# A change to a kernel

A Trainium2 kernel in Tile. Each change is traced through the code before it is run; then its result is given, and at the end why.

## The inputs

From the reference program:

~~~python
D_MODEL = 1024
BATCH = 1
SEQ = 512
DEPTH = 1
SSM_GROUP_CH = 16
SSM_WIDTH = D_MODEL // 2
SSM_GROUPS = SSM_WIDTH // SSM_GROUP_CH
SSM_STATE = 64
DT_MIN = 1e-3
DT_MAX = 1e-1
GMLP_WIDTH = D_MODEL // 2
GMLP_HEADS = 8
GMLP_HEAD_DIM = GMLP_WIDTH // GMLP_HEADS
CHUNK = 128
PROJ_WIDTH = SSM_WIDTH + 2 * GMLP_WIDTH + 2 * D_MODEL
N_EXPERTS = 32
TOP_K = 4
D_EXPERT = D_MODEL
SWIGLU_LIMIT = 7.0
SWIGLU_ALPHA = 1.702
ROUTE_BLOCK = 128
N_MOD = 6
EPS = 1e-6
kernel_name = 'hybrid_s5_gmlp_moe_block'
_first_inputs = setup_inputs
_narrow_inputs = setup_inputs
~~~

The reference program's inputs, by name, type and shape:

~~~text
x: float32 [1, 512, 1024]
c: float32 [1, 1024]
ada_w: float32 [1, 1024, 6144]
ada_b: float32 [1, 6144]
norm1_g: float32 [1, 1024]
w_in: float32 [1, 1024, 3584]
ssm_a_re: float32 [1, 32, 64]
ssm_a_im: float32 [1, 32, 64]
ssm_log_dt: float32 [1, 32]
ssm_b_re: float32 [1, 32, 64, 16]
ssm_b_im: float32 [1, 32, 64, 16]
ssm_c_re: float32 [1, 32, 16, 64]
ssm_c_im: float32 [1, 32, 16, 64]
ssm_d: float32 [1, 512]
ssm_glu_w: float32 [1, 512, 512]
ssm_glu_b: float32 [1, 512]
w_branch_a: float32 [1, 512, 1024]
gmlp_ln_g: float32 [1, 512]
gmlp_ln_b: float32 [1, 512]
gmlp_ws: float32 [1, 8, 128, 128]
gmlp_bs: float32 [1, 8, 128]
w_branch_b: float32 [1, 512, 1024]
w_out: float32 [1, 1024, 1024]
norm2_g: float32 [1, 1024]
router_w: float32 [1, 1024, 32]
router_b: float32 [1, 32]
moe_w_in: float32 [1, 32, 1024, 2048]
moe_b_in: float32 [1, 32, 2048]
moe_w_out: float32 [1, 32, 1024, 1024]
moe_b_out: float32 [1, 32, 1024]
final_g: float32 [1024]
~~~

## The kernel

This version passes the check below. Parts that the changes do not touch are left out, as marked.

~~~python
import math
from contextlib import ExitStack, nullcontext
import concourse.bass as bass
import concourse.tile as tile
from concourse import mybir
from concourse.bass import ds
from concourse._compat import with_exitstack
F32 = mybir.dt.float32
F32R = mybir.dt.float32r
BF16 = mybir.dt.bfloat16
I32 = mybir.dt.int32
U32 = mybir.dt.uint32
AF = mybir.ActivationFunctionType
OP = mybir.AluOpType
MAGIC = 12582912.0
TWO_PI_A = 6.28125
TWO_PI_B = 0.0019350051879882812
TWO_PI_C = 2.0 * math.pi - TWO_PI_A - TWO_PI_B
INV_TWO_PI = 1.0 / (2.0 * math.pi)
LN2_A = 0.693359375
LN2_B = math.log(2.0) - LN2_A
EPS = 1e-6
RSQRT_MAGIC = 1597463007.0
S, D = 512, 1024
NE, TOPK, DE = 32, 4, 1024
SLOT = 32
NBMAX = S // SLOT
LIMIT, ALPHA = 7.0, 1.702
def dap(src, offset, dims):
    return bass.AP(tensor=src.tensor, offset=src.offset + offset, ap=dims)
@with_exitstack
def tile_hybrid_block(ctx: ExitStack, tc: tile.TileContext, x, c, ada_w, ada_b, norm1_g, w_in,
# ... lines 33 to 38 left out
    PS = bass.MemoryType.PSUM
    const = ctx.enter_context(tc.tile_pool(name="const", bufs=1))
    big = ctx.enter_context(tc.tile_pool(name="big", bufs=nh))
    dram = ctx.enter_context(tc.tile_pool(name="dram", bufs=1, space=bass.MemoryType.DRAM))
    front = ExitStack()
    sm = front.enter_context(tc.tile_pool(name="sm", bufs=1))
    sst = ExitStack()
    ssm = sst.enter_context(tc.tile_pool(name="ssm", bufs=1, side="right"))
    wst = ExitStack()
    wsp = wst.enter_context(tc.tile_pool(name="wsp", bufs=3))
    psg = front.enter_context(tc.tile_pool(name="psg", bufs=4, space=PS))
    psm = front.enter_context(tc.tile_pool(name="psm", bufs=4, space=PS))
    def H(shape, dt=F32, name="h"):
        return big.tile(shape, dt, tag="H", name=name)
    def G():
        return psg.tile([128, 512], F32, tag="g", name="g")
    def M():
        return psm.tile([128, 512], F32, tag="m", name="m")
    def dump(name, ap):
        if dbg is not None and name in dbg:
            gp.dma_start(dbg[name], ap)
    jp = sm.tile([128, 128], I32, name="jp")
    gp.iota(jp, pattern=[[1, 128]], base=0, channel_multiplier=-1)
    ident = const.tile([128, 128], F32, name="ident")
    v.tensor_scalar(ident, jp, 0.0, None, op0=OP.is_equal)
    halfpi = const.tile([128, 1], F32, name="halfpi")
    v.memset(halfpi, math.pi / 2)
    iota_c = sm.tile([128, 128], F32, name="iota_c")
    gp.iota(iota_c, pattern=[[1, 128]], base=0, channel_multiplier=0,
            allow_small_or_imprecise_dtypes=True)
    ET = mybir.EngineType
    ordered = tc.manual_schedule(engines={ET.PE, ET.DVE, ET.Activation, ET.Pool})
    ordered.__enter__()
    sy = nc.sync
    rt, sml = ssm.tile([128, 128], F32, name="rt"), ssm.tile([128, 34], F32, name="sml")
    rows, cR = sm.tile([64, 128], F32, name="rows"), sm.tile([8, 128], F32, name="cR")
    v.memset(rt, 0.0)
    v.memset(rows, 0.0)
    sy.dma_start(sml[64:80, 0:2], dap(ssm_log_dt, 0, [[2, 16], [1, 2]]))
    sy.dma_start(rt[0:16, :], dap(ssm_a_re, 0, [[128, 16], [1, 128]]))
    sy.dma_start(rt[16:32, :], dap(ssm_a_im, 0, [[128, 16], [1, 128]]))
    sy.dma_start(cR, dap(c, 0, [[128, 8], [1, 128]]))
    gp.dma_start(sml[96:112, 2:34], dap(ssm_d, 0, [[32, 16], [1, 32]]))
# ... lines 82 to 85 left out
    def quarter_rows(src, offset):
        t = wsp.tile([128, 256], F32, tag="rb", bufs=3, name="rb")
        gp.dma_start(t, dap(src, offset, [[256, 4], [0, 32], [1, 256]]))
        return t
    def ada_load(vec):
        t = []
        for kk in range(4):
            w = H([128, 2, 1024], name="adaw")
            sy.dma_start(w, dap(ada_w, 2 * kk * 128 * 6144 + vec * 1024,
                                [[6144, 128], [128 * 6144, 2], [1, 1024]]))
            t.append(w)
        return t
    def wload(src, width, k0, col, n=4):
        w = H([128, 4, 512], name="wraw")
        for k in range(0, 4, n):
            sy.dma_start(w[:, k:k + n],
                         dap(src, (k0 + k) * 128 * width + col, [[width, 128], [128 * width, n], [1, 512]]))
        return w
    def wloads(src, width, K, col):
        return [wload(src, width, k0, col) for k0 in range(0, K, 4)]
    xt = []
    for i in range(2):
        t = H([128, 2, 1024], name="xt")
        for j in range(2):
            sy.dma_start(t[:, j], dap(x, (2 * i + j) * 128 * 1024, [[1024, 128], [1, 1024]]))
        xt.append(t)
    ada_h = {}
    raw_in = {0: []}
# ... lines 114 to 116 left out
    for half in range(2):
        for vec in (1, 0):
            ada_h[vec, half] = wloads(ada_w, 6144, 8, 1024 * vec + 512 * half)
        raw_in[0].append(wload(w_in, 3584, 4 * half, 0, 2))
        if half == 0:
            sy.dma_start(bre, dap(ssm_b_re, 0, [[16, 128], [2048, 16], [1, 16]]))
            sy.dma_start(bim, dap(ssm_b_im, 0, [[16, 128], [2048, 16], [1, 16]]))
    cdup = H([128, 2, 4, 2, 64], name="cdup")
    for a, src in ((0, ssm_c_re), (1, ssm_c_im)):
        for h in range(2):
            sy.dma_start(cdup[:, a, :, h, :], dap(src, 0, [[64, 128], [8192, 4], [1, 64]]))
    v.tensor_copy(rt[64:80, :].rearrange("p (a b) -> p a b", a=2),
                  sml[64:80, 0:2].unsqueeze(2).to_broadcast([16, 2, 64]))
    v.tensor_copy(rt[96:112, :].rearrange("p (a b) -> p a b", a=4),
                  sml[96:112, 2:34].unsqueeze(1).to_broadcast([16, 4, 32]))
    def rsqrt_steps(dst, ms, pool, n):
        t = pool.tile([128, n], F32, tag="rs_t", bufs=2, name="rs_t")
        u = pool.tile([128, n], F32, tag="rs_u", bufs=2, name="rs_u")
        yield v.tensor_scalar(t, ms, EPS, None, op0=OP.add)
        yield v.tensor_scalar(dst.bitcast(I32), t.bitcast(I32), -0.5, RSQRT_MAGIC, op0=OP.mult, op1=OP.add)
        for _ in range(3):
            yield v.tensor_mul(u, dst, dst)
            yield v.tensor_mul(u, u, t)
            yield v.tensor_scalar(u, u, -0.5, 1.5, op0=OP.mult, op1=OP.add)
            yield v.tensor_mul(dst, dst, u)
    def rsqrt_of(dst, ms, pool, n):
        for _ in rsqrt_steps(dst, ms, pool, n):
            pass
    def split(dst_hi, dst_lo, src, lo=v):
        sc.activation(dst_hi, src, AF.Copy)
        lo.tensor_sub(dst_lo, src, dst_hi)
    later = []
    class Later:
        def __init__(self, engine):
            self.engine = engine
        def __getattr__(self, op):
            return lambda *a, **k: later.append(lambda: getattr(self.engine, op)(*a, **k))
    lv, ls = Later(v), Later(sc)
    def later_run(n):
        for f in later[:n]:
            f()
        del later[:n]
    def tt(shape, name):
        return ssm.tile([128] + list(shape), F32, name=name)
    rps = M()
    pe.transpose(rps[:, 0:128], rt, ident)
    cols = tt([128], "cols")
    v.tensor_copy(cols, rps[:, 0:128])
    cps = M()
    pe.transpose(cps[:, 0:8], cR, ident[0:8, 0:8])
    cT = sm.tile([128, 8], F32, name="cT")
    sc.activation(cT, cps[:, 0:8], AF.Silu)
    vecs = sm.tile([128, 36], F32, name="vecs")
    b0_c, b1_c, g1_c = vecs[:, 0:8], vecs[:, 8:16], vecs[:, 16:24]
    glu_bc, bs_c = vecs[:, 24:28], vecs[:, 28:36]
    are, aim = cols[:, 0:16], cols[:, 16:32]
# ... lines 173 to 187 left out
    ki = ssm.tile([128, 16], I32, name="ki")
# ... lines 189 to 194 left out
    def reduce_angle(dst, src, kt):
        lv.tensor_scalar(kt, src, INV_TWO_PI, MAGIC, op0=OP.mult, op1=OP.add)
        lv.tensor_scalar(kt, kt, MAGIC, None, op0=OP.subtract)
        lv.scalar_tensor_tensor(dst, kt, -TWO_PI_A, src, op0=OP.mult, op1=OP.add)
        lv.scalar_tensor_tensor(dst, kt, -TWO_PI_B, dst, op0=OP.mult, op1=OP.add)
        lv.scalar_tensor_tensor(dst, kt, -TWO_PI_C, dst, op0=OP.mult, op1=OP.add)
        lv.tensor_scalar(dst, dst, -math.pi, math.pi, op0=OP.max, op1=OP.min)
# ... lines 202 to 218 left out
    LB = tt([2, 4, 16], "LB")
    LC = tt([2, 4, 16], "LC")
# ... lines 221 to 224 left out
    def cmul(dr, di, ar, ai, br, bi, p, q):
        lv.tensor_mul(p, ar, br)
        lv.tensor_mul(q, ai, bi)
        lv.tensor_sub(dr, p, q)
        lv.tensor_mul(p, ar, bi)
        lv.tensor_mul(q, ai, br)
        lv.tensor_add(di, p, q)
# ... lines 232 to 254 left out
    CB = tt([2, 4, 16], "CB")
# ... lines 256 to 269 left out
    ssq8, ssq = sm.tile([128, 2, 4], F32, name="ssq8"), sm.tile([128, 4], F32, name="ssq")
# ... lines 271 to 275 left out
    cTr = sm.tile([128, 8, 32], F32, name="cTr")
    ones32 = sm.tile([128, 32], F32, name="ones32")
# ... lines 278 to 281 left out
    rstd1 = sm.tile([128, 4], F32, name="rstd1")
# ... lines 283 to 292 left out
    def between_run(n):
        for f in between[:n]:
            f()
        del between[:n]
    def ada_products(vec, w):
        ada_rows[vec] = w, quarter_rows(ada_b, 1024 * vec), quarter_rows(norm2_g, 0) if vec == 4 else None
        a = w[0][:, 0]
        between.append(lambda: v.tensor_scalar(a, a, cT[:, 0:1], None, op0=OP.mult))
        for k in range(1, 8):
            between.append(lambda k=k: v.scalar_tensor_tensor(a, w[k // 2][:, k % 2], cT[:, k:k + 1], a,
                                                              op0=OP.mult, op1=OP.add))
    def ada_sum(w):
        ps = M()
        for q in range(4):
            pe.matmul(ps[32 * q:32 * q + 32, 0:256], ones32, w[0][:, 0, 256 * q:256 * q + 256], start=True, stop=True)
        return ps
    def to_cols(row, name):
        ps = M()
        for j in range(2):
            pe.transpose(ps[:, 128 * j:128 * j + 128], row[:, 128 * j:128 * j + 128], ident)
        col = const.tile([128, 8], F32, name=name)
        v.tensor_copy(col.rearrange("p (q j) -> p q j", j=2),
                      ps[:, 0:256].rearrange("p (j q r) -> p q j r", j=2, q=4)[:, :, :, 0])
        return col
    splits, split_done = [], [0]
    def product(acts, channel_major, evac, raws, lo=gp):
        P = dict(acts=acts, cm=channel_major, evac=evac, ws={}, base=len(splits), n=len(acts) // 2)
        for kp in range(P["n"]):
            splits.append((P, kp, raws[kp // 2][:, 2 * (kp % 2):2 * (kp % 2) + 2, :], lo))
        return P
    def split_to(n):
        for P, kp, raw, lo in splits[split_done[0]:n]:
            whi = wsp.tile([128, 2, 512], F32R, tag="whi", name="whi")
            wlo = wsp.tile([128, 2, 512], F32R, tag="wlo", name="wlo")
            split(whi, wlo, raw, lo)
            P["ws"][kp] = (whi, wlo)
        split_done[0] = max(split_done[0], min(n, len(splits)))
# ... lines 330 to 344 left out
    def step(P, kp, ahead=2, bank=G):
        if kp == 0:
            P["ps"] = [bank() for _ in range(4)]
        split_to(P["base"] + kp + 1 + ahead)
        for m in range(4):
            block(P, kp, m)
    def steps(P, ahead=2, bank=G):
        for kp in range(P["n"]):
            step(P, kp, ahead, bank)
    def expand(dre, dim, coef, xre, xim, tmp, k0, neg):
        def cc(i):
            return coef[:, i, :, k0:k0 + 4].rearrange("p t k -> p k t").unsqueeze(3).to_broadcast([128, 4, 4, 16])
        def xx(a_):
            return a_[:, k0:k0 + 4].unsqueeze(2).to_broadcast([128, 4, 4, 16])
# ... lines 359 to 372 left out
    def operators_b(qd):
        expand(Be[qd][0], Be[qd][1], CB, bre, bim, ex[qd][:, 1], 4 * qd, False)
    def transposed_b(qd):
        for a_ in range(2):
            ps = M()
            for j in range(4):
                pe.transpose(ps[:, 128 * j:128 * j + 128], Be[qd][a_][:, j], ident)
            sc.activation(BT[a_][:, 4 * qd:4 * qd + 4].rearrange("p a b -> p (a b)"), ps, AF.Copy)
    def t2(shape=(128, 512), name="t2"):
        return wsp.tile(list(shape), F32, tag="t2", bufs=2, name=name)
# ... lines 383 to 385 left out
    us = dram.tile([512, 4, 128], F32, name="us")
    zs = dram.tile([128, 16, 128], F32, name="zs")
    uT = []
    def evac_u(m, ps):
        if m == 0:
            uT.append(H([128, 4, 4, 128], name="uT"))
        sc.activation(uT[0][:, m], ps.rearrange("p (c t) -> p t c", t=4), AF.Copy)
        if m % 2:
            nc.scalar.dma_start(us[128 * m - 128:128 * m + 128].rearrange("(m p) t c -> p m t c", p=128),
                                uT[0][:, m - 1:m + 1])
    pu = product(hT, True, evac_u, raw_in[0])
    gg = {}
    raw_in[1] = wloads(w_in, 3584, 8, 512)
    pgu = product(hT, False, lambda m, ps: sc.activation(gg[0][:, m], ps, AF.Gelu_apprx_tanh), raw_in[1])
    a1, sh1 = sm.tile([128, 8], F32, name="a1"), sm.tile([128, 8], F32, name="sh1")
    def ada_half(vec, half, bank):
# ... lines 402 to 422 left out
    def h_in(k):
        hps[k] = ps = M()
        for i in range(4):
            pe.transpose(ps[:, 128 * i:128 * i + 128], xt[i // 2][:, i % 2, 128 * k:128 * k + 128], ident)
    def h_low():
        if low[0]:
            v.tensor_sub(*low[0])
        low[0] = None
    def h_out(k):
        h32 = t2(name="h32")
        v.tensor_scalar(h32, hps[k], a1[:, k:k + 1], sh1[:, k:k + 1], op0=OP.mult, op1=OP.add)
        sc.activation(hT[k][0], h32, AF.Copy)
        h_low()
        low[0] = (hT[k][1], h32, hT[k][0])
# ... lines 437 to 472 left out
    BT = [H([128, 16, 128], name="BT") for _ in range(2)]
# ... lines 474 to 510 left out
    CC = [H([128, 16, 128], name="CC") for _ in range(2)]
    IM = H([128, 16, 4, 32], name="IM")
# ... lines 513 to 534 left out
    for qd in range(4):
        for j in range(4):
            pr = 4 * qd + j
            o, both = kT[32 * j:32 * j + 32, 128 * qd:128 * qd + 128], slice(pr - pr % 2, pr - pr % 2 + 2)
            for a, (cm, last) in enumerate(((csel[:, 0], False), (cneg, True))):
                pe.matmul(o, cm[:, both].rearrange("p a b -> p (a b)"), Be[qd][a][:, j],
                          start=not last, stop=last)
    kTs = t2(name="kTs")
    v.tensor_copy(kTs, kT)
    raw_in[2] = wloads(w_in, 3584, 8, 1024)
    pgv = product(hT, False, lambda m, ps: sc.activation(gg[1][:, m], ps, AF.Gelu_apprx_tanh), raw_in[2])
    U = H([128, 16, 128], name="U")
    for t in range(4):
        sy.dma_start(U[32 * t:32 * t + 32], dap(us, 128 * t, [[512, 32], [32 * 512, 16], [1, 128]]))
    pidx = ssm.tile([128, 4], F32, name="pidx")
    pi = sm.tile([128, 2], I32, name="pi")
# ... lines 551 to 558 left out
    for qd in range(4):
        qs = slice(4 * qd, 4 * qd + 4)
        expand(CC[0][:, qs], CC[1][:, qs], LC, csel[:, 0], csel[:, 1], ex[qd][:, 0], 4 * qd, True)
    km = H([128, 16, 2, 16], name="km")
    kpv = kps.rearrange("p (k q h) -> p k q h", q=4, h=16)[:, :, 0:4:3]
# ... lines 564 to 575 left out
    def scan_in(qd):
        k0 = 4 * qd
        vps = []
        for a in range(2):
            ps = M()
            for j in range(4):
                pe.matmul(ps[:, 128 * j:128 * j + 128], BT[a][:, k0 + j], U[:, k0 + j], start=True, stop=True)
            vps.append(ps)
        cq, sq = [a[:, k0:k0 + 4].rearrange("p a b -> p (a b)") for a in (ct, st)]
        wk = H([128, 4, 512], name="wk")
# ... lines 586 to 596 left out
        ss = wsp.tile([128, 2, 4, 129], F32, tag="ss", bufs=1, name="ss")
# ... lines 598 to 609 left out
    def scan_out(qd):
        k0, ss = 4 * qd, state[qd]
        ps = M()
        for j in range(4):
            o = ps[:, 128 * j:128 * j + 128]
            pe.matmul(o, IM[:, k0 + j].rearrange("p a b -> p (a b)"), U[:, k0 + j], start=True, stop=False)
            pe.matmul(o, CC[0][:, k0 + j], ss[:, 0, j, 0:128], start=False, stop=False)
            pe.matmul(o, CC[1][:, k0 + j], ss[:, 1, j, 0:128], start=False, stop=True)
        zq = U[:, k0:k0 + 4]
        sc.activation(zq.rearrange("p a b -> p (a b)"), ps, AF.Gelu_apprx_tanh)
        nc.scalar.dma_start(zs[:, k0:k0 + 4], zq)
    sig = {}
    def gate(g, half, raws, lo=gp):
        sig[g, half] = t = H([128, 4, 512], name="sig")
        return product(hT, True, lambda m, ps, t=t: sc.activation(t[:, m], ps, AF.Sigmoid), raws, lo)
    scan_in(0)
    step(pgv, 0)
# ... lines 627 to 646 left out
    rows4 = dram.tile([4, 1024], F32, name="rows4")
    ada_rows = {}
    def ada_row(vec, r):
        between_run(8)
        w, rv, g2_ = ada_rows[vec]
        ps = ada_sum(w)
        if vec == 4:
            v.scalar_tensor_tensor(rv, ps[:, 0:256], 1.0, rv, op0=OP.add, op1=OP.add)
            v.tensor_mul(rv, rv, g2_)
        else:
            v.tensor_add(rv, ps[:, 0:256], rv)
        gp.dma_start(dap(rows4, 1024 * r, [[256, 4], [1, 256]]), rv[0:128:32, :])
        return rv
# ... lines 660 to 667 left out
    bst, mv = sm.tile([128, 4, 6], F32, name="bst"), sm.tile([128, 4, 2], F32, name="mv")
# ... lines 669 to 672 left out
    rstdv = sm.tile([128, 4], F32, name="rstdv")
# ... lines 674 to 689 left out
    for hh in range(4):
        ps = M()
        for j in range(2):
            hd = 2 * hh + j
            hs = slice(64 * hd, 64 * hd + 64)
            o = ps[:, 256 * j:256 * j + 256].rearrange("p (n c) -> p n c", n=4)
            pe.matmul(o, wsr[:, 1, hd], gv[:, :, hs], start=True, stop=True)
            v.scalar_tensor_tensor(gu[:, :, hs], o, bs_c[:, hd:hd + 1], gu[:, :, hs], op0=OP.add, op1=OP.mult)
    step(pg01, 3)
# ... lines 699 to 713 left out
    step(pg10, 2)
    raw_b.append(wloads(w_branch_b, 1024, 4, 512))
    def branch_b(half):
        t = sig[1, half]
        return product(umT, True, lambda m, ps: v.tensor_mul(t[:, m], ps, t[:, m]), raw_b[half])
    pb = [branch_b(0)]
    step(pg10, 3)
# ... lines 721 to 730 left out
    def evac_glu(m, ps):
        t = t2(name="gs")
        sc.activation(t, ps, AF.Sigmoid, bias=glu_bc[:, m:m + 1])
        v.tensor_mul(zt[:, m], t, zt[:, m])
        sc.activation(ahi[:, m], zt[:, m], AF.Copy)
        if low[0]:
            v.tensor_sub(*low[0])
        low[0] = (alo[:, m], zt[:, m], ahi[:, m])
        if m == 3:
            v.tensor_sub(*low[0])
            low[0] = None
# ... lines 742 to 761 left out
    sh2r = ada_row(3, 2)
    pglu = product([(zhi[:, k], zlo[:, k]) for k in range(4)], True, evac_glu, raw_glu)
    pb.append(branch_b(1))
    ada5 = ada_load(5)
    ada_products(5, ada5)
# ... lines 767 to 770 left out
    aT = [(ahi[:, k], alo[:, k]) for k in range(4)]
    pa = [product(aT, True, evac_a(half), raw_a[half], v) for half in range(2)]
    sst.close()
    mc = ctx.enter_context(tc.tile_pool(name="mc", bufs=1, side="right", reuse_waits="tile"))
# ... lines 775 to 785 left out
    qsel = mc.tile([128, 3, 128], F32, bufs=1, name="qsel")
    esel = mc.tile([128, 16], F32, bufs=1, name="esel")
# ... lines 788 to 805 left out
    acc = dram.tile([S + 64, 1024], F32, name="acc")
    hrow = dram.tile([S, 1024], F32, name="hrow")
    acc4, acc2 = acc.rearrange("t (q d) -> (t q) d", q=4), acc.rearrange("t (q d) -> (t q) d", q=2)
    hrow4, hrow2 = hrow.rearrange("t (q d) -> (t q) d", q=4), hrow.rearrange("t (q d) -> (t q) d", q=2)
    rc = mc.tile([128, 576], F32, name="rc")
# ... lines 811 to 824 left out
    def scale_columns(half):
        for t in raw_o[half]:
            gp.tensor_mul(t, t, g1[:, 512 * half:512 * half + 512].unsqueeze(1).to_broadcast([128, 4, 512]))
    scale_columns(0)
    x2 = []
    for i in range(2):
        t = H([128, 2, 1024], name="x2")
        sy.dma_start(t, dap(x, i * 256 * 1024, [[1024, 128], [128 * 1024, 2], [1, 1024]]))
        x2.append(t)
    step(pa[0], 0)
    cps = M()
# ... lines 836 to 840 left out
    cps = M()
    pe.matmul(cps[:, 0:32], one_row, rb, start=True, stop=True)
    v.tensor_copy(lbias, cps[:, 0:32])
    raw_o.append(wloads(w_out, 1024, 8, 512))
    scale_columns(1)
    W = {}
    def weight_loads():
        for e in range(n_exp):
            W[e] = ([], [])
            for k in range(8):
                t = H([128, 2, 1024], name="wi")
                nc.sync.dma_start(t, dap(moe_w_in, (e * 1024 + 128 * k) * 2048, [[2048, 128], [1, 2048]]))
                W[e][0].append(t)
                yield
            for k in range(4):
                t = H([128, 2, 1024], name="wo")
                nc.sync.dma_start(t, dap(moe_w_out, (e * 1024 + 256 * k) * 1024,
                                         [[1024, 128], [128 * 1024, 2], [1, 1024]]))
                W[e][1].append(t)
                yield
    loads, loaded = weight_loads(), [0]
    def prefetch(upto_):
        while loaded[0] < upto_ and next(loads, 1) is None:
            loaded[0] += 1
    gate2q = mc.tile([128, 256], F32, bufs=1, name="gate2q")
    gate2h = mc.tile([128, 512], F32, bufs=1, name="gate2h")
    for q in range(4):
        nc.scalar.dma_start(gate2q[32 * q:32 * q + 32], dap(rows4, 3072 + 256 * q, [[0, 32], [1, 256]]))
    for q in range(2):
        nc.scalar.dma_start(gate2h[64 * q:64 * q + 64], dap(rows4, 3072 + 512 * q, [[0, 64], [1, 512]]))
    po = [product(mT, False, lambda m, ps, half=half: after_out(half, m, ps), raw_o[half], v) for half in range(2)]
    steps(pa[1], 2, M)
    step(po[0], 0)
    step(po[0], 1)
    tri = sm.tile([128, 128], BF16, name="tri")
    v.tensor_scalar(tri, jp, 0.0, None, op0=OP.is_gt)
    ones = sm.tile([128, 128], BF16, name="ones")
    v.memset(ones, 1.0)
    pidf = sm.tile([128, 3], F32, name="pidf")
    pii = sm.tile([128, 2], I32, name="pii")
# ... lines 881 to 885 left out
    offs = mc.tile([128, 4], F32, name="offs")
# ... lines 887 to 892 left out
    reps = mc.tile([128, 5, 128], F32R, name="reps")
# ... lines 894 to 898 left out
    tok4 = sm.tile([128, 4], F32, name="tok4")
    for i in range(4):
        v.tensor_scalar(tok4[:, i:i + 1], ptok, float(128 * i + 1), None, op0=OP.add)
    hx = wsp.tile([128, 2, 4, 129], F32, tag="ss", bufs=1, name="hx").rearrange("p a b c -> p (a b c)")
    ssq2, rstd2 = sm.tile([128, 2, 4], F32, name="ssq2"), sm.tile([128, 4], F32, name="rstd2")
    lg = sm.tile([128, 4, 32], F32, name="lg")
    lps = {}
    m8, i8 = sm.tile([128, 4, 8], F32, name="m8"), sm.tile([128, 4, 8], U32, name="i8")
    wts, wsum, negm = [sm.tile([128, 4, n], F32, name=m) for n, m in ((4, "wts"), (1, "wsum"), (1, "negm"))]
    mk = hx[:, 512:768].bitcast(BF16).rearrange("p (i k e) -> p i k e", i=4, k=4)
    pos = mc.tile([128, 16], F32, name="pos")
# ... lines 910 to 913 left out
    pos2 = mc.tile([128, 16], F32, name="pos2")
    gp.tensor_copy(iota_l, iota_c)
    def transposes(i, j):
        xx = x2[i // 2][:, i % 2, 512 * j:512 * j + 512]
        ps = M()
        for k in range(4):
            pe.transpose(ps[:, 128 * k:128 * k + 128], xx[:, 128 * k:128 * k + 128], ident)
        xT = wsp.tile([128, 512], F32, tag="t2", bufs=2, name="xT")
        sc.activation(xT, ps, AF.Copy)
        return xT
    def logits(i, j, xT):
        ps = M()
        if j:
            pe.matmul(ps[:, 0:32], ident, lg[:, i], start=True, stop=False)
        for k in range(4):
            pe.matmul(ps[:, 0:32], xT[:, 128 * k:128 * k + 128], rw[:, 4 * j + k], start=(j == k == 0), stop=(k == 3))
        if j:
            lps[i] = ps[:, 0:32]
        else:
            sc.activation(lg[:, i], ps[:, 0:32], AF.Copy)
    def after_out(half, m, ps):
        xx = x2[m // 2][:, m % 2]
        hs = slice(512 * half, 512 * half + 512)
        v.tensor_add(xx[:, hs], ps, xx[:, hs])
        sc.activation(hx[:, 0:512], xx[:, hs], AF.Square, scale=1.0 / 32.0, accum_out=ssq2[:, half, m:m + 1])
        if half:
            nc.sync.dma_start(acc[128 * m:128 * m + 128], xx)
            prefetch(pf[m + 1])
    def norm(i):
        y = rstd2[:, i:i + 1]
        t, u = [sm.tile([128, 1], F32, tag=n, bufs=2, name=n) for n in ("rs1", "rs2")]
        yield v.tensor_scalar(t, ssq2[:, 0, i:i + 1], ssq2[:, 1, i:i + 1], EPS, op0=OP.add, op1=OP.add)
        yield v.tensor_scalar(y.bitcast(I32), t.bitcast(I32), -0.5, RSQRT_MAGIC, op0=OP.mult, op1=OP.add)
        yield v.tensor_scalar(t, t, -0.5, None, op0=OP.mult)
        for _ in range(3):
            yield v.tensor_scalar(u, y, y, t, op0=OP.mult, op1=OP.mult)
            yield v.scalar_tensor_tensor(y, u, 1.5, y, op0=OP.add, op1=OP.mult)
    def choose(i):
        y, ns = rstd2[:, i:i + 1], slice(4 * i, 4 * i + 4)
        yield v.scalar_tensor_tensor(lg[:, i], lps[i], y, lbias, op0=OP.mult, op1=OP.add)
        yield v.max(m8[:, i], lg[:, i])
        yield v.max_index(i8[:, i], m8[:, i], lg[:, i])
        yield v.tensor_tensor(mk[:, i], i8[:, i, 0:4].unsqueeze(2).to_broadcast([128, 4, 32]), i32, op=OP.is_equal)
        sc.activation(negm[:, i], m8[:, i, 0:1], AF.Copy, scale=-1.0)
        sc.activation(wts[:, i], m8[:, i, 0:4], AF.Exp, bias=negm[:, i], accum_out=wsum[:, i])
        sc.activation(rv[:, ns, 0], mk[:, i], AF.Copy, scale=tok4[:, i:i + 1])
    def scaled(i):
        xx = x2[i // 2][:, i % 2]
        h2 = xx if i < 3 else H([128, 1024], name="h2")
        sc.activation(h2, xx, AF.Copy, scale=rstd2[:, i:i + 1])
        nc.scalar.dma_start(hrow[128 * i:128 * i + 128], h2)
    def placed_from(i):
        pps = M()
        for j in range(i):
            for k in range(4):
                pe.matmul(pps[:, 0:32], ones, mk[:, j, k], start=(j == k == 0), stop=False)
        return pps
    def placed(i, pps):
        for k in range(4):
            pe.matmul(pps[:, 0:32], tri, mk[:, i, k], start=(i == k == 0), stop=(k == 3))
    def weights(i):
        ns = slice(4 * i, 4 * i + 4)
        yield v.reciprocal(wsum[:, i], wsum[:, i])
        yield v.tensor_scalar(wts[:, i], wts[:, i], wsum[:, i], None, op0=OP.mult)
        yield v.tensor_copy(w2[:, ns, 0], wts[:, i])
        yield v.tensor_sub(w2[:, ns, 1], wts[:, i], w2[:, ns, 0].bitcast(F32))
        yield v.tensor_mul(rv[:, ns, 1:3], mk[:, i].unsqueeze(2).to_broadcast([128, 4, 2, 32]),
                           w2[:, ns].bitcast(F32).unsqueeze(3).to_broadcast([128, 4, 2, 32]))
    def one_hots(p_, n, i):
        ns = slice(4 * i, 4 * i + 4)
        return v.tensor_tensor(oh[:, ns, 0:n], iota_l[:, 0:n].unsqueeze(1).to_broadcast([128, 4, n]),
                               p_[:, ns].unsqueeze(2).to_broadcast([128, 4, n]), op=OP.is_equal)
    def positions(i, pps):
        ns = slice(4 * i, 4 * i + 4)
        yield v.tensor_mul(pps_e, mk[:, i], pps[:, 0:32].unsqueeze(1).to_broadcast([128, 4, 32]))
        yield v.reduce_sum(pos[:, ns], pps_e, axis=mybir.AxisListType.X)
        yield one_hots(pos, 64, i)
    def later_hots(ch):
        v.tensor_scalar(pos2, pos, float(64 - 128 * ch), None, op0=OP.add)
        for i in range(4):
            one_hots(pos2, 128, i)
    def spread(t, n, i):
        for k in range(4 * i, 4 * i + 4):
            pe.matmul(t[0:n, 0:96], oh[:, k, 0:n], rv[:, k].rearrange("p a e -> p (a e)"),
                      start=(k == 0), stop=(k == 15))
    def chain(*gens):
        for g in gens:
            yield from g
    def in_turn(*gens):
        gens = list(gens)
        while gens:
            gens = [g for g in gens if next(g, in_turn) is not in_turn]
    step(po[0], 2)
    step(po[0], 3)
    prefetch(pf[0])
    xT, pps = {}, {}
    rv = H([128, 16, 3, 32], F32R, name="rx")
    oh = H([128, 16, 128], F32R, name="oh")
    slot_ps = M()
    po[1]["ps"] = [G() for _ in range(4)]
    for kp, m in [(0, m) for m in range(4)] + [(kp, m) for m in range(4) for kp in range(1, 4)]:
        split_to(len(splits) - 3 + (m if kp == 0 else 3))
        if (kp, m) == (3, 3):
            spread(slot_ps, 64, 0)
            in_turn(choose(2), positions(1, pps[1]))
        block(po[1], kp, m)
        if kp == 0:
            xT[m, 0] = transposes(m, 0)
            if m:
                logits(m - 1, 0, xT[m - 1, 0])
        elif kp == 1:
            if m == 0:
                logits(3, 0, xT[3, 0])
            else:
                xT[m - 1, 1] = transposes(m - 1, 1)
                scaled(m - 1)
        elif kp == 2 and m:
            logits(m - 1, 1, xT[m - 1, 1])
            if m > 1:
                pps[m - 2] = placed_from(m - 2)
                placed(m - 2, pps[m - 2])
        elif kp == 3 and m < 3:
            in_turn(*([chain(choose(m - 1), weights(m - 1))] if m else []), norm(m),
                    *([positions(m - 2, pps[m - 2])] if m > 1 else []))
    xT[3, 1] = transposes(3, 1)
    pps[2] = placed_from(2)
    placed(2, pps[2])
    in_turn(norm(3), chain(positions(2, pps[2]), weights(2)))
    logits(3, 1, xT[3, 1])
    spread(slot_ps, 64, 1)
    spread(slot_ps, 64, 2)
    pps[3] = placed_from(3)
    in_turn(choose(3))
    scaled(3)
    placed(3, pps[3])
    in_turn(weights(3), positions(3, pps[3]))
    spread(slot_ps, 64, 3)
    wst.close()
    rt = ctx.enter_context(tc.tile_pool(name="rt", bufs=1, side="right", reuse_waits="tile"))
    tab0, tabp = [rt.tile([128, 1, 32, 3], I32, name=m) for m in ("tab0", "tabp")]
    tab1 = rt.tile([128, 4, 32, 3], I32, name="tab1")
    tabl = dram.tile([18, 128, 96], I32, name="tabl")
    nbt = rt.tile([1, 33], I32, name="nbt")
    nbf = sm.tile([1, 33], F32, name="nbf")
    def tables(t, n, reps, tab, mul, o, ps_, tile_):
        N = tab.shape[1]
        r = tile_("slt")[0:n]
        sc.activation(r, t[0:n, 0:96], AF.Copy)
        ps = ps_()
        for b, rep in enumerate(reps):
            pe.matmul(ps[:, 96 * b:96 * b + 96], rep[0:n], r, start=True, stop=True)
        pv = ps[:, 0:96 * N].rearrange("p (n v e) -> p n v e", n=N, v=3)
        iv, em = [tile_(n).rearrange("p (n e) -> p n e", e=32)[:, 0:N] for n in ("iv", "em")]
        v.tensor_scalar(em, pv[:, :, 0], 0.0, None, op0=OP.is_equal)
        v.tensor_scalar(iv, pv[:, :, 0], mul, offs[:, o:o + 1], op0=OP.mult, op1=OP.add)
        v.scalar_tensor_tensor(tab[:, :, :, 0], em, 8192.0, iv, op0=OP.mult, op1=OP.add)
        v.scalar_tensor_tensor(tab[:, :, :, 1], em, offs[:, o + 1:o + 2], iv, op0=OP.mult, op1=OP.add)
        w_ = tab[:, :, :, 2].bitcast(F32)
        sc.activation(w_, pv[:, :, 1], AF.Copy)
        v.tensor_add(w_, w_, pv[:, :, 2])
    def front_tile(n):
        return sm.tile([128, 96], F32R, name=n) if n == "slt" else sm.tile([128, 64], F32, name=n)
    tables(slot_ps, 64, rep64, tab0, 2.0, 2, M, front_tile)
    cps = M()
    for j in range(4):
        for k in range(4):
            pe.matmul(cps[:, 0:32], ones, mk[:, j, k], start=(j == k == 0), stop=(j == k == 3))
    v.tensor_scalar(nbf[:, 0:32], cps[0:1, 0:32], 1.0 / SLOT, (SLOT - 1) / (2.0 * SLOT), op0=OP.mult, op1=OP.add)
    v.tensor_scalar(nbf[:, 0:32], nbf[:, 0:32], MAGIC, MAGIC, op0=OP.add, op1=OP.subtract)
    v.reduce_max(nbf[:, 32:33], nbf[:, 0:32], axis=mybir.AxisListType.X)
    v.tensor_copy(nbt, nbf)
    later_hots(1)
    ordered.__exit__(None, None, None)
    xab = [rt.tile([128, 512], F32, name=f"xab{a}") for a in range(2)]
    xce = [rt.tile([128, 768], F32, name=f"xce{a}") for a in range(2)]
    gp.memset(xab[0], 0.0)
    if upto < 3:
        front.close()
        return
    front.close()
    mo = ctx.enter_context(tc.tile_pool(name="mo", bufs=2, reuse_waits="tile"))
    pab = ctx.enter_context(tc.tile_pool(name="pab", bufs=1, space=PS, reuse_waits="tile"))
    pcd = ctx.enter_context(tc.tile_pool(name="pcd", bufs=3, space=PS, reuse_waits="tile"))
    pst = ctx.enter_context(tc.tile_pool(name="pst", bufs=2, space=PS, reuse_waits="tile"))
    def mo_tile(n):
        if n == "slt":
            return mo.tile([128, 256], F32, tag="yc", bufs=2, name=n)[:, 0:96].bitcast(F32R)
        return mo.tile([128, 256], F32, tag={"iv": "g", "em": "u"}[n], bufs=1, name=n)[:, 0:128]
    def PT():
        return pst.tile([128, 512], F32, tag="pt", name="pt")
    def gather(dst, rows_, idx, n):
        gp.indirect_dma_start(out=dst, out_offset=None, in_=rows_,
                              in_offset=bass.IndirectOffsetOnAxis(ap=idx, axis=0),
                              bounds_check=n * S - 1, oob_is_err=False)
    nbs = {}
    def gather_first(e):
        nbs[e] = nc.values_load(nbt[0:1, e:e + 1], min_val=0, max_val=NBMAX)
        gather(xab[e % 2], hrow2, tab0[:, 0, e, 0:1], 2)
    def gather_more(e):
        x_ = xce[e % 2]
        with tc.If(nbs[e] > 2):
            gather(x_[:, 0:512], hrow2, tabp[:, 0, e, 0:1], 2)
            with tc.If(nbs[e] > 4):
                gather(x_[:, 512:768], hrow4, tab1[:, 2, e, 0:1], 4)
    def transposed(src, n, tag, bufs, scaled=False, t=None):
        ps = PT()
        for j in range(n):
            pe.transpose(ps[:, 128 * j:128 * j + 128], src[:, 128 * j:128 * j + 128], ident)
        if t is None:
            t = mo.tile([128, 128 * n], F32, tag=tag, bufs=bufs, name=tag)
        if scaled:
            w = 16 * n
            for k in range(8):
                o = 128 * (k % n) + w * (k // n)
                sc.activation(t[:, o:o + w], ps[:, o:o + w], AF.Identity, scale=g2c[:, k:k + 1], bias=sh2c[:, k:k + 1])
        else:
            sc.activation(t, ps[:, 0:128 * n], AF.Copy)
        return t.rearrange("p (a b) -> p a b", a=n)
    def swiglu(p, act):
        g, u, sg = [mo.tile([128, 256], F32, tag=t, bufs=1, name=t) for t in ("g", "u", "s")]
        v.tensor_scalar(g, p[:, 0:256], LIMIT, None, op0=OP.min)
        sc.activation(sg, g, AF.Sigmoid, scale=ALPHA)
        v.tensor_scalar(u, p[:, 256:512], -LIMIT, LIMIT, op0=OP.max, op1=OP.min)
        v.tensor_mul(g, g, sg)
        v.scalar_tensor_tensor(act, u, 1.0, g, op0=OP.add, op1=OP.mult)
        return act
    def biased(o, s_, n, cols_, first=True):
        return pe.matmul(o, s_, bhl[:, n, cols_], start=first, stop=False)
    def acts(n, tag):
        return [mo.tile([128, 256], F32, tag=tag, bufs=n, name="act") for _ in range(n)]
    def ab_up(xT, wi, sel, n, p, between=None):
        for u in range(2):
            biased(p[u], sel[:, 1 + u], n, slice(0, 512))
        for k, u in [(k, u) for k in range(4) for u in range(2)] + [(k, u) for u in range(2) for k in range(4, 8)]:
            if between and (k, u) == (4, 0):
                between()
            for g in range(2):
                pe.matmul(p[u][64 * g:64 * g + 64, :].rearrange("p (a b) -> p a b", a=2),
                          xT[:, k % 4, 64 * (k // 4):64 * (k // 4) + 64],
                          wi[k][:, :, 512 * g + 256 * u:512 * g + 256 * u + 256], start=False, stop=(k == 7))
        return p
    def ab_down(p, aT, j, wo, ks):
        for k in ks:
            for g in range(2):
                pe.matmul(p[64 * g:64 * g + 64, :], aT[:, k % 2, 16 * (k - k % 4):16 * (k - k % 4) + 64],
                          wo[k // 2 + j][:, k % 2, 512 * g:512 * g + 512], start=False, stop=(j == 1 and k == 5))
    def ab_out(pd, aT0, aT1, wo, sel, n, row):
        for u in range(2):
            biased(pd[:, 256 * u:256 * u + 256], sel[:, 1 + u], n, slice(512, 768), u == 0)
        ab_down(pd, aT0, 0, wo, (0, 1))
        aT1 = aT1()
        ab_down(pd, aT0, 0, wo, (4, 5))
        ab_down(pd, aT1, 1, wo, (0, 1, 4, 5))
        y = mo.tile([128, 512], F32, tag="yab", bufs=2, name="yab")
        v.scalar_tensor_tensor(y, pd, row[:, 2:3].bitcast(F32), gate2h, op0=OP.mult, op1=OP.mult)
        give(y, acc2, row[:, 1:2])
    def PC():
        return pcd.tile([128, 512], F32, tag="pc", name="pc")
    def c_up(xT, wi, sel, n, act):
        p = PC()
        biased(p, sel[:, 0], n, slice(0, 512))
        N, w = xT.shape[1], 128 // (8 // xT.shape[1])
        for k in range(8):
            for g in range(4):
                pe.matmul(p[32 * g:32 * g + 32, :].rearrange("p (a b) -> p a b", a=2),
                          xT[:, k % N, w * (k // N):w * (k // N) + 32], wi[k][:, :, 256 * g:256 * g + 256],
                          start=False, stop=(k == 7))
        return swiglu(p, act)
    def c_down(aT, wo, sel, n, row):
        p = PC()
        biased(p[:, 0:256], sel[:, 0], n, slice(512, 768))
        for k in range(8):
            for g in range(4):
                pe.matmul(p[32 * g:32 * g + 32, 0:256], aT[:, k % 2, 32 * (k // 2):32 * (k // 2) + 32],
                          wo[k // 2][:, k % 2, 256 * g:256 * g + 256], start=False, stop=(k == 7))
        y = mo.tile([128, 256], F32, tag="yc", bufs=2, name="yc")
        v.scalar_tensor_tensor(y, p[:, 0:256], row[:, 2:3].bitcast(F32), gate2q, op0=OP.mult, op1=OP.mult)
        give(y, acc4, row[:, 1:2])
    def give(y, rows_, icol):
        gp.indirect_dma_start(out=rows_, out_offset=bass.IndirectOffsetOnAxis(ap=icol, axis=0),
                              in_=y, in_offset=None, compute_op=OP.add)
    def late_cols(e, ib):
        t = mo.tile([128, 3], I32, tag="lc", bufs=1, name="lc")
        gp.dma_start(t, tabl[ds(ib, 1), :, 3 * e:3 * e + 3].rearrange("o p w -> (o p) w"))
        return t
    late = dram.tile([NBMAX, 128, 256], F32, name="late")
    def of(ib):
        return late[ds(ib, 1)].rearrange("o p d -> (o p) d")
    gather_first(0)
    for t in xab[1:] + xce:
        gp.memset(t, 0.0)
    xTs = [mo.tile([128, 512], F32, bufs=1, name=f"xT{a}") for a in range(2)]
    sels = [mo.tile([128, 3, 128], F32R, bufs=1, name=f"sel{a}") for a in range(2)]
    xTl = mo.tile([128, 512], F32, bufs=1, name="xTl")
    last0 = mo.tile([128, 256], F32, bufs=1, name="last0")
    gp.memset(last0, 0.0)
    def start(e):
        if e:
            transposed(xce[e % 2][:, 0:512], 4, None, 1, True, xTl)
        transposed(xab[e % 2], 4, None, 1, True, xTs[e % 2])
        v.tensor_scalar(sels[e % 2], qsel, esel[:, e % 16:e % 16 + 1], None, op0=OP.mult)
    def later_tables(ch):
        t = PT()
        if ch > 1:
            later_hots(ch)
        for i in range(4):
            spread(t, 128, i)
        if ch == 1:
            start(0)
        tab = mo.tile([128, 512], F32, tag="yab", bufs=2, name="tl")[:, 0:384].bitcast(I32) if ch > 1 else None
        tab = tab.rearrange("p (n e w) -> p n e w", n=4, w=3) if ch > 1 else tab1
        tables(t, 128, rep32, tab, 4.0, 0, PT, mo_tile)
        if ch == 1:
            tables(t, 64, rep64, tabp, 2.0, 2, PT, mo_tile)
        gp.dma_start(tabl[4 * ch - 2:4 * ch + 2].rearrange("n p f -> p n f"), tab.rearrange("p n e w -> p n (e w)"))
    ordered = tc.manual_schedule(engines={ET.PE})
    ordered.__enter__()
    later_tables(1)
    with tc.If(nc.values_load(nbt[0:1, 32:33], min_val=0, max_val=NBMAX) > 6):
        for ch in (2, 3, 4):
            later_tables(ch)
    gather_more(0)
    gather_first(1)
    gather_more(1)
    first = dram.tile([1, 96], I32, name="first")
    nc.sync.dma_start(first, tab0[0:1].rearrange("p a e w -> p (a e w)"))
    prefetch(24)
    def expert(e):
        (wi, wo), n, nb = W[e], e // 16, nbs[e]
        x_, xT, sel = xce[e % 2], xTs[e % 2], sels[e % 2]
        xT, xL = [t.rearrange("p (a b) -> p a b", a=4) for t in (xT, xTl)]
        if e + 2 < n_exp:
            gather_first(e + 2)
            gather_more(e + 2)
        act, last = acts(2, "act"), [last0] + acts(2, "actc")
        def up_late():
            with tc.For_i(5, nb, 1) as ib:
                xl = mo.tile([128, 256], F32, tag="yc", bufs=2, name="xl")
                v.memset(xl, 0.0)
                gather(xl, hrow4, late_cols(e, ib)[:, 0:1], 4)
                al = mo.tile([128, 256], F32, tag="yc", bufs=2, name="al")
                c_up(transposed(xl, 2, "xc", 2, True), wi, sel, n, al)
                gp.dma_start(of(ib), al)
        def down_late():
            with tc.For_i(5, nb, 1) as ib:
                al = mo.tile([128, 256], F32, tag="yc", bufs=2, name="al")
                gp.dma_start(al, of(ib))
                c_down(transposed(al, 2, "ac", 3), wo, sel, n, late_cols(e, ib))
        with tc.If(nb > 2):
            if e == 0:
                transposed(x_[:, 0:512], 4, None, 1, True, xTl)
            with tc.If(nb > 3) as four:
                p = ab_up(xL, wi, sel, n, [PC(), PC()])
                for t, a_ in zip(p, last):
                    swiglu(t, a_)
                with tc.If(nb > 4):
                    c_up(transposed(x_[:, 512:768], 2, "xc", 2, True), wi, sel, n, last[2])
                    with tc.If(nb > 5):
                        up_late()
            with four.Else():
                c_up(xL, wi, sel, n, last[0])
        lT = []
        def between():
            lT.append(transposed(last[0], 2, "ac", 3))
            if e + 1 < n_exp:
                start(e + 1)
        p = ab_up(xT, wi, sel, n, [pab.tile([128, 512], F32, tag=f"pu{u}", name="pu") for u in range(2)], between)
        for t, a_ in zip(p, act):
            swiglu(t, a_)
        aT0 = transposed(act[0], 2, "aab", 2)
        with tc.If(nb > 2):
            with tc.If(nb > 3) as four:
                ab_out(PC(), lT[0], lambda: transposed(last[1], 2, "ac", 3), wo, sel, n, tabp[:, 0, e])
                with tc.If(nb > 4):
                    c_down(transposed(last[2], 2, "ac", 3), wo, sel, n, tab1[:, 2, e])
                    with tc.If(nb > 5):
                        down_late()
            with four.Else():
                c_down(lT[0], wo, sel, n, tab1[:, 0, e])
        ab_out(pab.tile([128, 512], F32, tag="pd", name="pd"), aT0, lambda: transposed(act[1], 2, "aab", 2),
               wo, sel, n, tab0[:, 0, e])
        if e + 2 < n_exp:
            prefetch(12 * (e + 3))
    for e in range(n_exp):
        expert(e)
    ordered.__exit__(None, None, None)
    ordered = tc.manual_schedule(engines={ET.DVE, ET.Activation, ET.Pool})
    ordered.__enter__()
    fg = H([128, 1024], name="fg")
    nc.sync.dma_start(fg, dap(final_g, 0, [[0, 128], [1, 1024]]))
    f16 = mo.tile([128, 4, 4], F32, bufs=1, name="fs")
    fs, fr, ft, fu = [f16[:, n] for n in range(4)]
    fin = [H([128, 2, 1024], name="fin") for _ in range(4)]
    for i in range(4):
        nc.sync.dma_start(fin[i][:, 0], acc[128 * i:128 * i + 128])
    def final_rsqrt(r):
        t, u, y = ft[:, r], fu[:, r], fr[:, r]
        yield v.tensor_scalar(t, fs[:, r], EPS, None, op0=OP.add)
        yield v.tensor_scalar(y.bitcast(I32), t.bitcast(I32), -0.5, RSQRT_MAGIC, op0=OP.mult, op1=OP.add)
        yield v.tensor_scalar(t, t, -0.5, None, op0=OP.mult)
        for _ in range(3):
            yield v.tensor_mul(u, y, y)
            yield v.tensor_mul(u, u, t)
            yield v.scalar_tensor_tensor(y, u, 1.5, y, op0=OP.add, op1=OP.mult)
    sq = mo.tile([128, 1024], BF16, tag="g", bufs=1, name="sq")
    def final_square(i):
        sc.activation(sq, fin[i][:, 0], AF.Square, scale=1.0 / 32.0, accum_out=fs[:, i:i + 1])
    def final_mul(i, eng=v, lo=0, hi=1024):
        eng.tensor_mul(fin[i][:, 1, lo:hi], fin[i][:, 0, lo:hi], fg[:, lo:hi])
    def final_out(i, lo=0, hi=1024, eng=None):
        o, r = fin[i][:, 1, lo:hi], fr[:, i:i + 1]
        if eng is sc:
            sc.activation(o, o, AF.Copy, scale=r)
        else:
            v.tensor_scalar(o, o, r, None, op0=OP.mult)
    def final_store(i):
        nc.sync.dma_start(dap(out, i * 128 * 1024, [[1024, 128], [1, 1024]]), fin[i][:, 1])
    for i in range(4):
        final_square(i)
    final_mul(0)
    r0, r1_, r2 = [final_rsqrt(slice(a, b)) for a, b in ((0, 1), (1, 2), (2, 4))]
    final_mul(2, gp)
    final_mul(3, gp)
    for _ in zip(range(4), r0):
        pass
    final_mul(1)
    in_turn(chain(r0, (final_out(0, lo, lo + 256) for lo in range(0, 1024, 256))), r1_)
    final_store(0)
    final_out(1, eng=sc)
    final_store(1)
    for _ in r2:
        pass
    for i in (2, 3):
        final_out(i, 0, 640)
        final_out(i, 640, 1024, sc)
        final_store(i)
    ordered.__exit__(None, None, None)
_INS = ['x', 'c', 'ada_w', 'ada_b', 'norm1_g', 'w_in', 'ssm_a_re', 'ssm_a_im', 'ssm_log_dt',
        'ssm_b_re', 'ssm_b_im', 'ssm_c_re', 'ssm_c_im', 'ssm_d', 'ssm_glu_w', 'ssm_glu_b',
        'w_branch_a', 'gmlp_ln_g', 'gmlp_ln_b', 'gmlp_ws', 'gmlp_bs', 'w_branch_b', 'w_out',
        'norm2_g', 'router_w', 'router_b', 'moe_w_in', 'moe_b_in', 'moe_w_out', 'moe_b_out',
        'final_g']
def kernel(**inputs):
    import numpy as np
    import concourse.bacc as bacc
    from concourse.bass_utils import run_bass_kernel_spmd
    nc = bacc.Bacc("TRN2", target_bir_lowering=False, num_devices=1)
    arrays, args = {}, []
    for name in _INS:
        a = np.ascontiguousarray(inputs[name])
        arrays[f"in_{name}"] = a
        args.append(nc.dram_tensor(f"in_{name}", a.shape, mybir.dt.from_np(a.dtype),
                                   kind="ExternalInput").ap())
    args.append(nc.dram_tensor("out", (1, S, D), F32, kind="ExternalOutput").ap())
    with tile.TileContext(nc) as tc:
        tile_hybrid_block(tc, *args)
    r = run_bass_kernel_spmd(nc, [arrays], core_ids=[0])
    return r.results[0]["out"]
~~~

## The check

Each version is built for the chip and then run in the instruction-level simulator with its race detector on. The run must end, and the outputs must be finite and agree with the reference within bounds. A version can fail by a data race, a semaphore race, a deadlock, NaN or inf, wrong values, a read of memory that it has not written, or a refusal by the build. The simulator fills memory that was never written with NaN and refuses most reads of bytes that still belong to an earlier tile. Tile gives a tile its slot at its first write; tiles of one tag take their slots in the order in which the code first writes them, while other ready work may be reordered; a deadlock over slots is found when the kernel is built.

## Change 1, to the kernel above

~~~diff
--- before.py
+++ after.py
@@ -1085,7 +1085,7 @@
     later_hots(1)
     ordered.__exit__(None, None, None)
     xab = [rt.tile([128, 512], F32, name=f"xab{a}") for a in range(2)]
-    xce = [rt.tile([128, 768], F32, name=f"xce{a}") for a in range(2)]
+    xce = [rt.tile([128, 768], F32, name=f"xce{a}") for a in range(3)]
     gp.memset(xab[0], 0.0)
     if upto < 3:
         front.close()
@@ -1110,7 +1110,7 @@
         nbs[e] = nc.values_load(nbt[0:1, e:e + 1], min_val=0, max_val=NBMAX)
         gather(xab[e % 2], hrow2, tab0[:, 0, e, 0:1], 2)
     def gather_more(e):
-        x_ = xce[e % 2]
+        x_ = xce[e % 3]
         with tc.If(nbs[e] > 2):
             gather(x_[:, 0:512], hrow2, tabp[:, 0, e, 0:1], 2)
             with tc.If(nbs[e] > 4):
@@ -1208,8 +1208,6 @@
     last0 = mo.tile([128, 256], F32, bufs=1, name="last0")
     gp.memset(last0, 0.0)
     def start(e):
-        if e:
-            transposed(xce[e % 2][:, 0:512], 4, None, 1, True, xTl)
         transposed(xab[e % 2], 4, None, 1, True, xTs[e % 2])
         v.tensor_scalar(sels[e % 2], qsel, esel[:, e % 16:e % 16 + 1], None, op0=OP.mult)
     def later_tables(ch):
@@ -1240,7 +1238,7 @@
     prefetch(24)
     def expert(e):
         (wi, wo), n, nb = W[e], e // 16, nbs[e]
-        x_, xT, sel = xce[e % 2], xTs[e % 2], sels[e % 2]
+        x_, xT, sel = xce[e % 3], xTs[e % 2], sels[e % 2]
         xT, xL = [t.rearrange("p (a b) -> p a b", a=4) for t in (xT, xTl)]
         if e + 2 < n_exp:
             gather_first(e + 2)
@@ -1252,29 +1250,28 @@
                 v.memset(xl, 0.0)
                 gather(xl, hrow4, late_cols(e, ib)[:, 0:1], 4)
                 al = mo.tile([128, 256], F32, tag="yc", bufs=2, name="al")
-                c_up(transposed(xl, 2, "xc", 2, True), wi, sel, n, al)
+                c_up(transposed(xl, 2, "xc", 1, True), wi, sel, n, al)
                 gp.dma_start(of(ib), al)
         def down_late():
             with tc.For_i(5, nb, 1) as ib:
                 al = mo.tile([128, 256], F32, tag="yc", bufs=2, name="al")
                 gp.dma_start(al, of(ib))
-                c_down(transposed(al, 2, "ac", 3), wo, sel, n, late_cols(e, ib))
+                c_down(transposed(al, 2, "ac", 2), wo, sel, n, late_cols(e, ib))
         with tc.If(nb > 2):
-            if e == 0:
-                transposed(x_[:, 0:512], 4, None, 1, True, xTl)
+            transposed(x_[:, 0:512], 4, None, 1, True, xTl)
             with tc.If(nb > 3) as four:
                 p = ab_up(xL, wi, sel, n, [PC(), PC()])
                 for t, a_ in zip(p, last):
                     swiglu(t, a_)
                 with tc.If(nb > 4):
-                    c_up(transposed(x_[:, 512:768], 2, "xc", 2, True), wi, sel, n, last[2])
+                    c_up(transposed(x_[:, 512:768], 2, "xc", 1, True), wi, sel, n, last[2])
                     with tc.If(nb > 5):
                         up_late()
             with four.Else():
                 c_up(xL, wi, sel, n, last[0])
         lT = []
         def between():
-            lT.append(transposed(last[0], 2, "ac", 3))
+            lT.append(transposed(last[0], 2, "ac", 2))
             if e + 1 < n_exp:
                 start(e + 1)
         p = ab_up(xT, wi, sel, n, [pab.tile([128, 512], F32, tag=f"pu{u}", name="pu") for u in range(2)], between)
@@ -1283,9 +1280,9 @@
         aT0 = transposed(act[0], 2, "aab", 2)
         with tc.If(nb > 2):
             with tc.If(nb > 3) as four:
-                ab_out(PC(), lT[0], lambda: transposed(last[1], 2, "ac", 3), wo, sel, n, tabp[:, 0, e])
+                ab_out(PC(), lT[0], lambda: transposed(last[1], 2, "ac", 2), wo, sel, n, tabp[:, 0, e])
                 with tc.If(nb > 4):
-                    c_down(transposed(last[2], 2, "ac", 3), wo, sel, n, tab1[:, 2, e])
+                    c_down(transposed(last[2], 2, "ac", 2), wo, sel, n, tab1[:, 2, e])
                     with tc.If(nb > 5):
                         down_late()
             with four.Else():
~~~

### Trace

1. The hunks in order.
- Hunk 1: `xce` grows from 2 to 3 tiles of [128, 768] F32 in SBUF pool `rt` (new name `xce2`).
- Hunk 2: `gather_more(e)` writes `xce[e % 3]`.
- Hunk 3: `start(e)` loses its transpose of `xce[e % 2][:, 0:512]` into `xTl` (one `pt` PSUM tile, 4 PE transposes, 8 activations).
- Hunk 4: `expert(e)` reads `xce[e % 3]`.
- Hunk 5: tag "xc" goes from 2 slots to 1 and tag "ac" from 3 to 2 in `up_late`, `down_late`, the `nb > 4` branch and `between`; the transpose into `xTl` runs inside `tc.If(nb > 2)` for every e.
- Hunk 6: "ac" is given 2 slots in the down half.

2. SBUF per partition. `xce2` adds 768 × 4 = 3072 B. An "xc" or "ac" tile is `[128, 128 * n]` F32 with n = 2, so 1024 B; one slot fewer of each frees 2048 B. The net growth is 1024 B. The total cannot be formed, since `nh` is in lines left out. All four "ac" calls now say 2 and both "xc" calls say 1, so each tag is declared consistently.

3. Who writes `xce2` before its first read? `for t in xab[1:] + xce: gp.memset(t, 0.0)` runs over the whole list, so all three tiles are zeroed before `gather_more(0)`. Rows that a gather skips (`oob_is_err=False`, index plus 8192) hold zeros or an earlier expert's finite rows. GpSimd writes SBUF here, not PSUM, which is legal. No NaN enters from this tile.

4. Rotation by three. In `expert(e)`, `gather_more(e + 2)` is written before the reads of `x_`.
- Prologue: `gather_more(0)` writes `xce0`, `gather_more(1)` writes `xce1`.
- e = 0: gather for 2 writes `xce2`; reads `xce0`.
- e = 1: gather for 3 writes `xce0`; reads `xce1`. The readers of `xce0` were traced in expert 0.
- e = 16: gather for 18 writes `xce0`; reads `xce1`, written in expert 14 by `gather_more(16)`, 16 % 3 = 1.
- e = 29: gather for 31 writes `xce1`; reads `xce2`.
- e = 30 and 31: no gathers; they read `xce0` and `xce1`, filled for 30 and 31.

Does a gather overwrite rows before their expert reads them? (e + 2) % 3 never equals e % 3 or (e + 1) % 3. The write runs under `nbs[e] > 2` and the read under `nb > 2` with `nb = nbs[e]`; columns 512:768 are both written and read under `> 4`. Every read meets its own expert's rows.

5. `xTl`. The write now stands first in `tc.If(nb > 2)`. The readers are `ab_up(xL, ...)` and `c_up(xL, ...)`, both in branches nested in that same block. The 8 activations write `o = 128 * (k % 4) + 64 * (k // 4)`, width 64: 0, 128, 256, 384, 64, 192, 320, 448, which covers all 512 columns. If expert 0 has nb ≤ 2, `xTl` is neither written nor read. The next write, in a later expert's block, follows these matmuls through Tile's write-after-read tracking on the tile `xTl`.

6. What goes with the removed lines of `start`. They held a wait on the gather into `xce` and a wait on the earlier readers of `xTl`; both move with the transpose into the If block. The remaining lines, the transpose of `xab[e % 2]` and the write of `sels[e % 2]`, have their own dependencies on their own tiles. `xab[e % 2]` is transposed in `start(e)`, traced inside expert e−1, before `gather_first(e + 2)` in expert e overwrites it; that order is untouched.

7. PSUM. The Trainium skill, "PSUM — Partial Sum Buffer", gives 8 banks and warns that two engines on one bank and quadrant at once collide. The count is `pab` 3 (pu0, pu1, pd), `pcd` 3, `pst` 2, total 8, with no growth. The moved `pt` tile is written by four transposes and read by ScalarE alone, after them, all within the block. On PE its neighbours are the tail of the previous `ab_out` into `pd` and the `biased` matmuls into a `pc` tile, different banks. The `lambda` transposes inside an open `pd` or `pc` group write a `pt` bank, so no accumulation bits of the group are cleared.

8. "xc" with one slot. In the `nb > 4` branch the tile is written by 8 activations and read by the 32 matmuls of `c_up`. The next "xc" tile is in the `up_late` loop, first trip ib = 5. Does its write wait on something that waits on it? The earlier tile's readers need only a `pc` tile and `wi`; they are traced earlier and do not depend on the loop. Each trip allocates one tile and finishes reading it in the same trip. One slot suffices.

9. "ac" with two slots. Tiles in trace order for expert e:
- A = `lT[0]`, written in `between`, outside any If. It is read in `ab_out` under `four` and in `c_down(lT[0], ...)` under `four.Else()`.
- B, from `last[1]`, written and read inside `ab_out`.
- C, from `last[2]`, under `nb > 4`.
- D, in the `down_late` loop.

A is live until the Else branch, so it holds one slot throughout the `four` branch. Can B, C and D share the other? B's readers are `ab_down(pd, aT1, 1, wo, (0, 1, 4, 5))`, all traced before C's transposes, and none needs C. C's activation then waits for those PE matmuls, which wait on B's activation, earlier on ScalarE. C's readers are the matmuls of `c_down`, traced before the loop, so D takes the slot after them. The peak is two live tiles, A plus one.

10. Does C have to take A's slot in turn? If slots went round strictly, C would land on A while the Else still names A, and the build would report a deadlock. A tile gets a slot at its first write from those released, and B's is releasable by step 9. How the builder releases tiles inside nested conditional blocks, the Trainium skill does not say, so this stays a doubt and not a finding. Across experts, A of e+1 is written after the whole down block of e, when both slots are free; for e = 31 nothing follows.

11. Weighing. No printed line gives a race, an unwritten read or wrong rows. The possible faults are both at build: a slot deadlock on "ac" if B's slot is not handed to C, and a refusal for the extra 1024 B. The riskiest new access is the transpose of `xce[e % 3]` after `gather_more(e + 2)` has been traced, closed by `x_ = xce[e % 3]` in `gather_more` with three tiles, all zeroed by the memset loop. The forecast is a pass.

Verdict before the run: it passes the check (chance of passing: 70 in 100).

### Result

The version deadlocked.

~~~text
DeadlockException: Deadlock detected!
Tile ac_3929 (needed by I-3925, BassTileConditionalBlock from kernel.py::1284) is waiting for a slot of tag 'ac' (without tag= or offset=, a tile's tag is its name) of pool 'mo' (bufs=2); only 1 of that tag's slots is held (by ac_3841), but this control-flow block can't start until as many are free as its body uses.
If the tiles on a line above must be live at the same time, raise bufs= for their tag or give some of them another tag.
  line 1365, in kernel: with tile.TileContext(nc) as tc:
~~~

## Trying a fix

The message names the conditional block at line 1284, the down half's `with tc.If(nb > 4):`. Its wanted tile `ac_3929` is likely C of step 9, the transpose of `last[2]`. The held `ac_3841` is likely A, `lT[0]`, kept for `four.Else()`. The body holds C and, in `down_late`, D, so it evidently asks for two slots at its start. Of two slots A holds one; one is free. Step 9 let D follow C in one slot, but the block claims before either runs. Cutting "ac" from 3 to 2 set this off. The repair tried here is to supply a third "ac" slot without more space. The up half's "xc" tiles are equally large and dead before `between` writes A, so both groups can share three slots.

~~~diff
--- before.py
+++ after.py
@@ -1251,5 +1251,5 @@
                 gather(xl, hrow4, late_cols(e, ib)[:, 0:1], 4)
                 al = mo.tile([128, 256], F32, tag="yc", bufs=2, name="al")
-                c_up(transposed(xl, 2, "xc", 1, True), wi, sel, n, al)
+                c_up(transposed(xl, 2, "ac", 3, True), wi, sel, n, al)
                 gp.dma_start(of(ib), al)
         def down_late():
@@ -1257,5 +1257,5 @@
                 al = mo.tile([128, 256], F32, tag="yc", bufs=2, name="al")
                 gp.dma_start(al, of(ib))
-                c_down(transposed(al, 2, "ac", 2), wo, sel, n, late_cols(e, ib))
+                c_down(transposed(al, 2, "ac", 3), wo, sel, n, late_cols(e, ib))
         with tc.If(nb > 2):
             transposed(x_[:, 0:512], 4, None, 1, True, xTl)
@@ -1265,5 +1265,5 @@
                     swiglu(t, a_)
                 with tc.If(nb > 4):
-                    c_up(transposed(x_[:, 512:768], 2, "xc", 1, True), wi, sel, n, last[2])
+                    c_up(transposed(x_[:, 512:768], 2, "ac", 3, True), wi, sel, n, last[2])
                     with tc.If(nb > 5):
                         up_late()
@@ -1272,5 +1272,5 @@
         lT = []
         def between():
-            lT.append(transposed(last[0], 2, "ac", 2))
+            lT.append(transposed(last[0], 2, "ac", 3))
             if e + 1 < n_exp:
                 start(e + 1)
@@ -1281,7 +1281,7 @@
         with tc.If(nb > 2):
             with tc.If(nb > 3) as four:
-                ab_out(PC(), lT[0], lambda: transposed(last[1], 2, "ac", 2), wo, sel, n, tabp[:, 0, e])
+                ab_out(PC(), lT[0], lambda: transposed(last[1], 2, "ac", 3), wo, sel, n, tabp[:, 0, e])
                 with tc.If(nb > 4):
-                    c_down(transposed(last[2], 2, "ac", 2), wo, sel, n, tab1[:, 2, e])
+                    c_down(transposed(last[2], 2, "ac", 3), wo, sel, n, tab1[:, 2, e])
                     with tc.If(nb > 5):
                         down_late()
~~~

With A holding one of three slots, two stay free for C and D, as in the version that passed. The up half writes at most two such tiles in its block, and no "ac" tile of an earlier expert is still needed there. "xc" disappears, so the total stays at three slots of 1024 B. The net growth of 1024 B from `xce2` remains, and its room rests on left-out lines. Chance of passing: 80 in 100.

The patched version passed the check.

The run confirms that three shared "ac" slots satisfy the build, and that the net growth of 1024 B from `xce2` fits; the patched version was not run on a chip. The patch cures the fault for the check and keeps `xce` at three tiles. It gives up the separate "xc" slot, so up-half and down-half tiles now wait on one tag. The six hunks were only run together.

## Why change 1 failed

The rule comes from the message: this control-flow block cannot start until as many slots of the tag are free as its body uses. The held tile cannot come back first, since `c_down(lT[0], ...)` under `four.Else()` is traced after the block. Before the change, bufs=3 left two slots free beside it.

By the code only two "ac" tiles are live at once, so the objection is to slot reservation.

On a chip. The build stops while the instructions are being ordered, so no program exists and nothing reaches a chip.

The trace in hindsight. Step 9's "The peak is two live tiles, A plus one." holds as a count of live tiles, but its "so D takes the slot after them" does not settle the build. It assumed that slots pass from tile to tile inside nested blocks as in straight-line code, and never counted the tiles under `with tc.If(nb > 4):` as one demand at the block's entry.

Step 10 named the right tag and failure but the wrong mechanism, and step 11 repeated it: "if B's slot is not handed to C". The message shows only one slot held, so B's was likely free.

Step 8's "One slot suffices" is not contradicted: the build's message names no "xc" tile, and no such tile is held from outside. The patched version merges that tag into "ac", so it does not test the step. The second doubt, the extra 1024 B, was no fault: the patched version takes as many bytes as the failing one, three slots of 1024 B, and passes.

To carry over. When bufs is lowered for a tag used inside `tc.If` or `tc.For_i`, count at each block's entry the slots still held by tiles that were written before it and that its body does not use, and compare the tag's other slots with the slots that the body uses, nested loops included. The number of tiles written in the body can be higher than the number of free slots: in the patched version the down half's `with tc.If(nb > 2):` contains B, C and D with only two slots free beside A, and it passes. Peak liveness alone does not settle it. Tiles of equal size from another tag that are dead by then can share the slots without more space.
